# A change to a kernel

A Trainium2 kernel in Tile. Each change is traced through the code before it is run; then its result is given, and at the end why.

## The inputs

From the reference program:

~~~python
D_MODEL = 1024
BATCH = 1
SEQ = 512
DEPTH = 2
D_MIX = D_MODEL
HEAD_DIM = 64
DIFF_HEADS = D_MIX // 256
DIFF_QK_DIM = HEAD_DIM
DIFF_V_DIM = 2 * HEAD_DIM
DSA_HEADS = D_MIX // 256
DSA_DIM = HEAD_DIM
IDX_HEADS = D_MIX // 128
IDX_DIM = HEAD_DIM
FOX_HEADS = D_MIX // 256
FOX_DIM = HEAD_DIM
DIFF_WIDTH = DIFF_HEADS * DIFF_V_DIM
DSA_WIDTH = DSA_HEADS * DSA_DIM
FOX_WIDTH = FOX_HEADS * FOX_DIM
DSA_TOPK_MAX = 256
Q_BLOCK = 128
ROPE_THETA = 10000.0
LN_EPS = 1e-5
SUBLN_EPS = 1e-5
NEG_INF = -1e30
DEEPNORM_ALPHA = (2 * DEPTH) ** 0.25
DEEPNORM_BETA = (8 * DEPTH) ** -0.25
IDX_WEIGHT_SCALE = (IDX_HEADS * IDX_DIM) ** -0.5
VALUE_COLS = ('diff_v', 'dsa_v', 'fox_v')
IN_WIDTH = sum(n for _, n in IN_SPLITS)
GRID_W = 64
CTX_LEN = 256
N_MIXERS = 3
N_HEADS = 16
N_KV_HEADS = 4
HEAD_DIM_2 = D_MODEL // N_HEADS
Q_PER_KV = N_HEADS // N_KV_HEADS
QKV_DIM = (N_HEADS + 2 * N_KV_HEADS) * HEAD_DIM_2
ATTN_SCALE = HEAD_DIM_2 ** -0.5
BLOCK_Q = 128
WINDOW = 128
def setup_inputs(seed=0):
    out = dict(first_inputs(seed))
    for name, value in second_inputs(seed + 1).items():
        if name != "x":
            out[name + "_2"] = value
    return out
def setup_inputs(seed=0):
    import zlib
    import numpy as np
    out = dict(_drawn_inputs(seed))
    spreads = {}
    factors = {'b_f': 36.799,
     'lam_q1': 3.129,
     'lam_k1': 3.135,
     'lam_q2': 3.63,
     'g_subln': 8.0,
     'g_attn_2': 6.941,
     'sink_a_2': 8.0,
     'gq_b_2': 8.0,
     'gk_b_2': 8.0,
     'b_group_2': 4.978,
     'b_router_2': 7.699}
    for name, (base, spread) in spreads.items():
        noise = np.random.default_rng([zlib.crc32(name.encode()), seed]).standard_normal(out[name].shape)
        drawn = base * np.exp(spread * noise) if base else spread * noise
        out[name] = __import__('jax').numpy.asarray(drawn.astype(out[name].dtype))
    for name, factor in factors.items():
        out[name] = (out[name] * factor).astype(out[name].dtype)
    return out
~~~

## The kernel

This version passes the check below. Parts that the changes do not touch are left out, as marked.

~~~python
import math
from contextlib import ExitStack, nullcontext
import numpy as np
import concourse.bass as bass
import concourse.tile as tile
from concourse import mybir
from concourse.bass import ds
from concourse.masks import make_identity
F32 = mybir.dt.float32
F32R = mybir.dt.float32r
BF = mybir.dt.bfloat16
I32 = mybir.dt.int32
AF = mybir.ActivationFunctionType
ALU = mybir.AluOpType
AX = mybir.AxisListType
ET = mybir.EngineType
PSUM = bass.MemoryType.PSUM
DRAM = bass.MemoryType.DRAM
P = 128
S = 512
CT = 256
D = 1024
NT = S // P
NE = 32
FH = 512
NL = 2
# ... lines 27 to 30 left out
ALPHA = float((2 * NL) ** 0.25)
CAP = 96
SPC = NE * CAP // P
NPG = 11
# ... lines 35 to 40 stand in the diff
C_DQ, C_DK, C_DV, C_SQ, C_SK, C_SV, C_IQ, C_IK, C_IW, C_FQ, C_FK, C_FV, C_FF, C_GT = (
    0, 512, 1024, 1536, 1792, 1856, 1920, 2432, 2496, 2504, 2760, 3016, 3272, 3276)
def host_tables():
    f32 = np.float32
    t = np.arange(S)
# ... lines 46 to 63 left out
class WStream:
# ... lines 65 to 67 left out
        self.tiles = []
# ... lines 69 to 72 left out
    def ahead(self, n):
        while len(self.tiles) < min(len(self.specs), self.used + n) and len(self.tiles) != self.stop:
            self.tiles.append(self.k.load_granule(*self.specs[len(self.tiles)][1:]))
# ... lines 76 to 81 left out
        self.tiles[self.used] = None
        self.used += 1
        return t
    def stop_after(self, key):
        self.stop = max(i for i, x in enumerate(self.specs) if x[0] == key) + 1
class Kernel:
    def __init__(self, nc, tc, ctx, a):
        self.nc, self.tc, self.a = nc, tc, a
        pool = lambda n, **k: ctx.enter_context(tc.tile_pool(name=n, bufs=1, **k))
        self.cp = pool("cp")
        self.wk = pool("wk")
        self.pg = pool("pgs")
        self.ps = ExitStack()
        ctx.enter_context(self.ps)
        self.psum(False)
        self.dp = pool("dp", space=DRAM)
        self.back = []
        self.pend = None
        self.alone, self.other = True, None
        self.ws = WStream(self)
        self.consts()
    def w4(self, name="w4", dt=F32, shape=(P, 1024)):
        return self.wk.tile(list(shape), dt, name=name, tag="w4", bufs=4)
    def w2(self, name="w2", dt=F32, shape=(P, 512)):
        return self.wk.tile(list(shape), dt, name=name, tag="w2", bufs=6)
    def pt(self, which, name, dt=F32):
        return self.wk.tile([P, 1536], dt, name=name, tag=which, bufs=2)
    def raw(self):
        return self.wk.tile([P, 4, 256], F32, name="raw", tag="raw", bufs=3)
    def sm(self, n, name="sm", dt=F32):
        if n <= 16:
            return self.wk.tile([P, n], dt, name=name, tag="sm", bufs=32)
        return self.wk.tile([P, n], dt, name=name, tag="sml", bufs=12)
    def page(self, shape, dt=F32, name="pg"):
        assert int(np.prod(shape)) <= 2048
        return self.pg.tile([P] + list(shape), dt, name=name, tag="pg", bufs=NPG)
    def wpage(self, shape, dt, name):
        return self.pg.tile([P] + list(shape), dt, name=name, tag="W", bufs=NW)
# ... lines 120 to 123 left out
    def mm(self):
        if not self.alone or not self.wide:
            return self.pp.tile([P, 512], F32, name="mm", tag="mm", bufs=1 if self.wide else 2)
        if self.other is None:
            t = self.sc()
            self.other = t[:, 512:]
            return t[:, :512]
        t, self.other = self.other, None
        return t
    def sc(self):
        return self.pp.tile([P, 1024], F32, name="sc", tag="sc", bufs=2)
    def sc2(self, n):
        if not self.wide:
            return [self.pp.tile([P, 512], F32, name="sc", tag="sc", bufs=3)[:, :n] for _ in range(2)]
        t = self.sc()
        return [t[:, 512 * m:512 * m + n] for m in range(2)]
    def set_alone(self, on):
        self.alone, self.other = on, None
    def av(self):
        return self.pp.tile([P, 512], F32, name="av", tag="av", bufs=1)
    def ta(self):
        return self.pp.tile([P, 512], F32, name="ta", tag="ta", bufs=2)
    def consts(self):
        nc, cp, a = self.nc, self.cp, self.a
        self.ident = cp.tile([P, P], F32, name="ident")
# ... lines 149 to 156 left out
        nc.gpsimd.affine_select(self.trib, self.onesb, pattern=[[1, P]], base=-1, channel_multiplier=-1,
                                compare_op=ALU.is_ge, fill=0.0)
        self.trif = cp.tile([P, P], F32, name="trif")
        nc.gpsimd.affine_select(self.trif, self.onesf, pattern=[[1, P]], base=0, channel_multiplier=-1,
                                compare_op=ALU.is_ge, fill=0.0)
# ... lines 162 to 164 left out
        nc.gpsimd.affine_select(self.maskf, z, pattern=[[-1, P]], base=0, channel_multiplier=1,
                                compare_op=ALU.is_ge, fill=NEG)
# ... lines 167 to 169 left out
        nc.gpsimd.affine_select(ml, z, pattern=[[1, P]], base=0, channel_multiplier=-1,
                                compare_op=ALU.is_ge, fill=NEG)
        self.maskl = cp.tile([P, P], BF, name="maskl")
        nc.vector.tensor_copy(self.maskl, ml)
        self.io = cp.tile([P, P], F32, name="io")
        nc.gpsimd.iota(self.io, pattern=[[1, P]], base=0, channel_multiplier=0, allow_small_or_imprecise_dtypes=True)
# ... lines 176 to 181 left out
        nc.gpsimd.iota(rid, pattern=[[0, 1]], base=0, channel_multiplier=1, allow_small_or_imprecise_dtypes=True)
# ... lines 183 to 194 left out
        self.nc.gpsimd.tensor_tensor(out, in_, self.nhalf.to_broadcast([P, n]), op=ALU.pow)
    def touch(self, t, late):
        self.nc.gpsimd.tensor_copy(t[0:1, 0:1], late[0:1, 0:1])
    def after(self, box):
        return self.tc.issue_after(box["last"].ins) if box else nullcontext()
# ... lines 200 to 203 left out
    def bg(self, n):
        pri = self.tc.cur_priority
        self.tc.cur_priority = pri + BACK
        while n > 0 and self.back:
            try:
                next(self.back[0])
                n -= 1
            except StopIteration:
                self.back.pop(0)
        self.tc.cur_priority = pri
    def load_granule(self, parts, n, eng):
        nc = self.nc
        rw = self.raw()
        for src, p0, p1, o, wd in parts:
            nc.sync.dma_start(rw[p0:p1, :, o:o + wd], src)
        g = self.wpage([2, 4, 256], F32R, "W")
        hi = g[:, 0, :, :n]
        nc.scalar.copy(hi, rw[:, :, :n])
        (nc.vector if eng else nc.gpsimd).tensor_tensor(g[:, 1, :, :n], rw[:, :, :n], hi.bitcast(F32), op=ALU.subtract)
        return g
    def plan_w(self, key, w, cols, both=False):
        for kh in range(2):
            parts, o = [], 0
            for c0, wd in cols:
                parts.append((w[kh * 512:(kh + 1) * 512, c0:c0 + wd].rearrange("(k p) c -> p k c", p=P), 0, P, o, wd))
                o += wd
            self.ws.plan(key, parts, o, both and kh)
    def gran_mm(self, ps, xh, xl, sl, g, kh, c0, n, first, last):
# ... lines 232 to 237 left out
    def chunk_units(self, key, xh, xl, ntl, n, consume, gate=None, fine=False):
        gs = [self.ws.take(key) for _ in range(2)]
        for u in range(ntl // 2):
# ... lines 241 to 248 left out
            late = consume(u, ps)
# ... lines 250 to 253 left out
        for _ in self.chunk_units(*args):
            self.bg(4)
    def col_units(self, key, xh, xl, ntok, consume, gate=None):
        nc = self.nc
        gs = [self.ws.take(key) for _ in range(2)]
        for h in range(2):
# ... lines 260 to 267 left out
            late = consume(h, ps)
# ... lines 269 to 272 left out
        for _ in self.col_units(*args):
            self.bg(4)
    def pipeline(self, units, fill=None, bg=2, ada=0):
# ... lines 276 to 293 left out
    def split_evac(self, hi, lo, ps, scale=None):
# ... lines 295 to 301 left out
    def alloc_T(self, n, name):
        if n == CT:
            return [self.page([8, n], F32R, name=name) for _ in range(2)]
        return [Pair(*(self.page([4, n], F32R, name=name) for _ in range(2))) for _ in range(2)]
# ... lines 306 to 315 left out
    def stack(self, srcs, u, hi, lo, scale=None):
# ... lines 317 to 325 left out
    def rope(self, ps, u, nh, out, dup=False):
# ... lines 327 to 352 left out
        nm = self.sm(2, "nm")
# ... lines 354 to 372 left out
        ps = self.mm()
# ... lines 374 to 379 left out
        W = self.a["w_in"][l]
# ... lines 381 to 390 left out
        for nme, base in (("dq", C_DQ), ("dk", C_DK), ("dv", C_DV), ("gt", C_GT)):
# ... lines 392 to 425 left out
        def rope_units(key, dst, p0, scl, gate=None):
# ... lines 427 to 432 left out
        def gate_units(cs, gm, gate=None):
# ... lines 434 to 526 left out
        st = {"done": -1}
# ... lines 528 to 552 left out
        xT = None if last else self.alloc_T(S, "xT")
# ... lines 554 to 585 left out
                        end["last"] = nc.tensor.matmul(av[64 * m:64 * m + 64, j, :], value_of(j, m, kb),
                                                       w["pt"][:, m, kb, :], start=(kb == 0), stop=(kb == i),
                                                       tile_position=(0, 64 * m))
# ... lines 589 to 612 left out
        ps = self.out_mm(wos, mT[0], mT[1], t)
        r = rr[t // 2][:, t % 2, hf * 512:(hf + 1) * 512]
        self.nc.vector.scalar_tensor_tensor(r, r, ALPHA, ps, op0=ALU.mult, op1=ALU.add)
    def layer_norm(self, t, r, gb, xT):
        nc = self.nc
        st = self.sm(12, "st").rearrange("p (a b) -> p a b", b=6)
# ... lines 619 to 658 left out
                    nc.tensor.matmul(av[:, h, :], w["pt"][:, kb, :], vp[:, kb, h * P:(h + 1) * P],
                                     start=(kb == 0), stop=(kb == i))
# ... lines 661 to 695 left out
        ps = self.ta()
# ... lines 697 to 703 left out
        hi = self.w2("ch", F32R)
        lo = self.w2("cl", F32R)
# ... lines 706 to 715 left out
    def ada_prep(self):
        nc, a = self.nc, self.a
        cs = self.sm(16, "cs").rearrange("p (k r) -> p k r", r=2)
# ... lines 719 to 726 left out
    def ada_steps(self):
        nc, a = self.nc, self.a
        order = [(l, g, hh) for l in range(NL) for g in range(12) for hh in range(2)]
        tiles = {}
        def load(n):
            if n >= len(order) or n >= self.ada_end:
                return
            l, g, hh = order[n]
            w = a["w_ada_2"][l].rearrange("(p k) c -> p k c", k=8)
            c0 = g * 512 + hh * 256
            tiles[n] = []
            for kh in range(2):
                t = self.w4("ada", F32, (P, 4, 256))
                nc.sync.dma_start(t, w[:, 4 * kh:4 * kh + 4, c0:c0 + 256])
                tiles[n].append(t)
        def finish(l, g, s, b):
            cs = slice(g * 512, g * 512 + 512)
            ps = self.mm()[0:2, :]
            nc.tensor.matmul(ps, self.fr[:, 0:2], s, start=True, stop=True)
            nc.vector.tensor_tensor(b, ps, b, op=ALU.add)
            nc.gpsimd.dma_start(self.mods[l][0:2, cs], b)
        fin = None
        for n, (l, g, hh) in enumerate(order):
# ... lines 750 to 758 left out
            ps = self.mm()[:, :256]
# ... lines 760 to 763 left out
            nc.scalar.copy(s[:, hh * 256:hh * 256 + 256], ps)
            if fin:
                fin()
                fin = None
            if hh == 1:
                fin = lambda l=l, g=g, s=s, b=b: finish(l, g, s, b)
            yield
# ... lines 771 to 777 stand in the diff
        else:
            pgx = self.page([2, D], F32, name="mod")
            m = [pgx[:, x, :] for x in range(2)]
        for x in range(2):
# ... lines 782 to 792 stand in the diff
        ss = self.sm(1, "ss")
        nc.scalar.activation(junk, x, AF.Square, accum_out=ss)
        ve = self.sm(1, "ve")
        nc.vector.tensor_scalar(ve, ss, 1.0 / D, 1e-6, op0=ALU.mult, op1=ALU.add)
# ... lines 797 to 808 stand in the diff
            for c in range(4):
                for kh in range(2):
                    parts = []
                    for e in range(2):
                        r0 = kh * 512 + e * 256
                        parts.append((Wo[r0:r0 + 256, 256 * c:256 * c + 256].rearrange("(k p) c -> p k c", p=64),
                                      64 * e, 64 * e + 64, 0, 256))
                    self.ws.plan(key, parts, 256, kh)
# ... lines 817 to 819 left out
        def q(r, cs):
# ... lines 821 to 858 left out
        nc.vector.tensor_reduce(ss, sq, axis=AX.X, op=ALU.add)
# ... lines 860 to 865 left out
    def kv_units(self, l, r, xT, ntl, kc, vv, fine=False):
        nc = self.nc
        ctx = r == 1
        off = 512 if ctx else 0
        def use_k(u, ps):
            kt = self.w2("kt").rearrange("p (t d) -> p t d", t=2)
            src = ps
            if l == 1:
                kn = kt if ctx else self.w2("kn").rearrange("p (t d) -> p t d", t=2)
                self.qk_norm(ps, 4, self.gk, kn)
                src = kn
            if not ctx:
                for tt in range(2):
                    self.rope2(src[:, tt, :], 2 * u + tt, 4, kt[:, tt, :].rearrange("p (h d) -> p h d", d=64))
            elif l == 0:
                nc.scalar.copy(kt, ps)
            return lambda: self.stack([kt[:, :, 0:128], kt[:, :, 128:256]], u, kc[0][:, :, off:], kc[1][:, :, off:], None)
        def use_v(u, ps):
            o = 4 if ctx else 0
            nc.scalar.copy(vv[:, o + 2 * u:o + 2 * u + 2, :], ps)
        yield from self.chunk_units((l, "k", r), xT[0], xT[1], ntl, 256, use_k, None, fine)
        yield from self.chunk_units((l, "v", r), xT[0], xT[1], ntl, 256, use_v, None, fine)
    def q_units(self, l, cs, xT, raw, fine=False):
        nc = self.nc
        for c in cs:
            rw = raw(c)
            def use(u, ps, rw=rw):
                src = ps
                if l == 1:
                    src = self.w2("qn").rearrange("p (t d) -> p t d", t=2)
                    self.qk_norm(ps, 4, self.gq, src)
                for tt in range(2):
                    nc.scalar.copy(rw[:, 2 * u + tt], src[:, tt, :].rearrange("p (e h d) -> p h e d", e=2, d=64))
            yield from self.chunk_units((l, "q", 0, c), xT[0], xT[1], NT, 256, use, None, fine)
# ... lines 900 to 931 left out
    def attend(self, c, j, i, qp, lat, kc, vv, box, avs, ns, end, done):
        nc = self.nc
        G = c // 2
# ... lines 935 to 991 left out
                    end["last"] = nc.tensor.matmul(box["av"][64 * e:64 * e + 64, x, :], vv[:, kb, g * 64:(g + 1) * 64],
                                                   w["pt"][:, e * nb + b, :], start=(b == 0), stop=(b == nb - 1),
                                                   tile_position=(0, 64 * e))
# ... lines 995 to 998 left out
        ps = self.out_mm(wos, mT[0], mT[1], t)
# ... lines 1000 to 1003 left out
        for _ in range(n):
# ... lines 1005 to 1007 left out
    def block2_attn(self, l, raw, first, kc, vv, more):
        nc, a = self.nc, self.a
        halves = [[None, None], [None, None]]
# ... lines 1011 to 1015 left out
        def store(c, j, n, sl):
            G, k = c // 2, 2 * (c % 2) + j
            def f(av):
# ... lines 1019 to 1022 left out
                hi, lo = halves[0][G], halves[1][G]
# ... lines 1024 to 1042 left out
        rr, wos, st = [None] * 2, [], {"done": -1}
# ... lines 1044 to 1052 left out
        def out(t):
            if t == 0:
                wos.extend(self.ws.take((l, "wo", 0)) for _ in range(4))
                st["gt"] = self.w4("gta")
                self.mod_row(st["gt"], l, 0, 2)
            if t % 2 == 0:
                rr[t // 2] = self.page([2, D], F32, name="rr")
                self.touch(rr[t // 2][:, 0, :], prep[3, 1][0][0][:, 0, :].bitcast(F32))
                nc.sync.dma_start(rr[t // 2], self.xs[t * P:(t + 2) * P, :].rearrange("(t p) d -> p t d", p=P))
            self.out2(t, 0, mT, wos, st["gt"], rr[t // 2][:, t % 2, 0:512])
        def fill():
            subs = [(c, j) for c in range(4) for j in range(2)]
# ... lines 1065 to 1070 stand in the diff
                    make(*subs[nxt])
                    nxt += 1
                if x >= 24 and t < NT and st["done"] >= t:
                    out(t)
# ... lines 1075 to 1080 left out
        wos2 = [self.ws.take((l, "wo", 0)) for _ in range(4)]
# ... lines 1082 to 1108 left out
    def ctx_out(self, l, mT):
        nc, a = self.nc, self.a
        xt = [self.w4("xc") for _ in range(2)]
# ... lines 1112 to 1114 left out
        for hf in range(2):
            gt = self.w2("gtc")
# ... lines 1117 to 1140 left out
        self.eid = self.cp.tile([P, 6, 2], F32, name="eid", tag="eid")
        self.pie = self.cp.tile([P, 6, 2], F32, name="pie", tag="pie")
        self.base = self.cp.tile([P, NE], F32, name="base", tag="base")
        nc.gpsimd.iota(self.base, pattern=[[CAP, NE]], base=0, channel_multiplier=0, allow_small_or_imprecise_dtypes=True)
        self.ixs = self.cp.tile([P, 2 * SPC], F32, name="ixs", tag="ixs")
# ... lines 1146 to 1149 left out
        ts = nc.vector.tensor_scalar
        si = self.sm(2, "si", I32)
        sp = self.sm(4, "sp", I32)
# ... lines 1153 to 1170 left out
    def ffn_in(self, l, r, t, xt, xstore):
        nc, a = self.nc, self.a
        tt, ts, stt = nc.vector.tensor_tensor, nc.vector.tensor_scalar, nc.vector.scalar_tensor_tensor
# ... lines 1174 to 1179 left out
        else:
            pgx = self.page([2, D], F32, name="hf")
            h, hT = pgx[:, 0, :], pgx[:, 1, :]
# ... lines 1183 to 1185 left out
        if hT is None:
            hT = self.pt("pt", "hfT")[:, :D]
        hT = hT.rearrange("p (k c) -> p k c", c=P)
# ... lines 1189 to 1194 left out
        ps = self.ta()[:, :40]
# ... lines 1196 to 1198 left out
        tt(lg, ps, self.br, op=ALU.add)
# ... lines 1200 to 1213 left out
        ef = self.eid[:, t, :]
# ... lines 1215 to 1222 left out
        tt(Ob, O[0], O[1], op=ALU.add)
        stt(dn, e2, 1.0, gs, op0=ALU.add, op1=ALU.mult)
# ... lines 1225 to 1228 left out
        nc.tensor.matmul(pf[:, 0:NE], self.trib, Ob, start=True, stop=True)
        nc.tensor.matmul(pf[:, NE:], self.onesb, Ob, start=True, stop=True)
        pos, jk, slot, big = self.sm(32, "pos"), self.sm(32, "jk"), self.sm(2, "slot"), self.sm(2, "big")
        tt(pos, self.base, pf[:, 0:NE], op=ALU.add)
        tt(self.base, self.base, pf[:, NE:], op=ALU.add)
        for j in range(2):
            stt(jk, O[j], 1.0, pos, op0=ALU.mult, op1=ALU.mult, accum_out=slot[:, j:j + 1])
        pie = self.pie[:, t, :]
        stt(pie, ef, -float(CAP), slot, op0=ALU.mult, op1=ALU.add)
        ts(big, pie, float(CAP), BIG, op0=ALU.is_ge, op1=ALU.mult)
        tt(slot, slot, big, op=ALU.add)
        yield
# ... lines 1241 to 1253 stand in the diff
        T = nt * P
        NOV = min(31, 2 * T // P + (2 * T) // (4 * CAP) + 1)
        wg, wu, wd = a["w_gate_2"][l], a["w_up_2"][l], a["w_down_2"][l]
        order = iter([(nm, e, w, h) for e in range(NE) for nm, w in (("g", wg), ("u", wu), ("d", wd)) for h in range(2)])
        pgs, seq = {}, [0]
        tt, ts, stt = nc.vector.tensor_tensor, nc.vector.tensor_scalar, nc.vector.scalar_tensor_tensor
        red = nc.vector.tensor_reduce
        B = lambda ap, sh: ap.to_broadcast([P] + list(sh))
        def load(n):
            for _ in range(n):
                nx = next(order, None)
                if nx is None:
                    return
                nm, e, w, h = nx
                if seq[0] % (NPG + NW) < NPG:
                    t = self.page([2048], F32, name="we")
                else:
                    t = self.wpage([2048], F32, "we")
                if seq[0] < NPG + NW:
                    self.touch(t, late[0 if seq[0] < NPG else 1])
                seq[0] += 1
                nc.sync.dma_start(t, w[e].rearrange("(p k) f -> p (k f)", p=P)[:, h * 2048:(h + 1) * 2048])
                pgs[nm, e, h] = t
        def gather(x, col):
# ... lines 1278 to 1285 stand in the diff
            hT = self.pt("p", "hT")[:, :D].rearrange("p (k c) -> p k c", c=P)
            for hb in range(2):
                tr = self.ta().rearrange("p (k c) -> p k c", c=P)
                for j in range(4):
                    nc.tensor.transpose(tr[:, j, :], xt[:, hb * 4 + j::8], self.ident)
                nc.vector.tensor_copy(hT[:, hb * 4:hb * 4 + 4, :], tr)
            return hT
        def project(nm, ps, hT, units, ks):
            for k in ks:
                for (c0, w, e) in units:
                    wt = pgs[nm, e, k // 4].rearrange("p (k f) -> p k f", k=4)
                    nc.tensor.matmul(ps[c0:c0 + w, :], hT[:, k, c0:c0 + w], wt[:, k % 4, :], start=(k == 0),
                                     stop=(k == 7), tile_position=pos_(w, c0))
        def gated(gu):
            s = self.w2("s")
            nc.scalar.activation(s, gu[0], AF.Silu)
            tt(s, s, gu[1], op=ALU.mult)
            return s
        def turn_s(s):
            tr = self.ta().rearrange("p (k c) -> p k c", c=P)
            for j in range(4):
                nc.tensor.transpose(tr[:, j, :], s[:, j::4], self.ident)
# ... lines 1308 to 1314 stand in the diff
                for j in range(4):
                    for (c0, w, e) in units:
# ... lines 1317 to 1329 stand in the diff
        xts = [self.w4(f"xg{i}") for i in range(2)]
        for x_ in xts:
# ... lines 1332 to 1338 stand in the diff
        cmx = self.sm(1, "cmx")
        cmi = self.cp.tile([P, 1], I32, name="cmi", tag="cmi")
        tt(cnt, self.base, eb, op=ALU.subtract)
        red(cmx, cnt, axis=AX.X, op=ALU.max)
        nc.vector.tensor_copy(cmi, cmx)
        load(NPG + NW)
        units = [[(c0, 32, (q * P + c0) // CAP) for c0 in range(0, P, 32)] for q in range(SPC)]
        for q in range(2):
            gather(xts[q], ixx[:, q:q + 1])
        hT = turn(xts[0])
        gu = self.sc2(512)
        at = 0
        for q in range(SPC):
            more = q + 1 < SPC
            project("g", gu[0], hT, units[q], range(at, 8))
            if more:
                hTn = turn(xts[(q + 1) % 2])
                if q + 2 < SPC:
                    gather(xts[q % 2], ixx[:, q + 2:q + 3])
            project("u", gu[1], hT, units[q], range(8))
            s = gated(gu)
            if more:
                gun = self.sc2(512)
            early = more and all(("g", u[2], 1) in pgs for u in units[q + 1])
            if early:
                project("g", gun[0], hTn, units[q + 1], range(0, 2))
            aT = turn_s(s)
# ... lines 1366 to 1452 stand in the diff
        self.xcs = self.dp.tile([CT, D], F32, name="xcs")
        self.hd = self.dp.tile([S + CT, D], F32, name="hd")
        self.yb = self.dp.tile([2 * (S + CT), D], F32, name="yb")
        self.mods = [self.dp.tile([2, 6 * D], F32, name=f"mods{l}") for l in range(NL)]
        self.tok = self.cp.tile([P, 6, 2], F32, name="tok")
        nc.gpsimd.iota(self.tok, pattern=[[2 * P, 6], [1, 2]], base=1, channel_multiplier=2,
                       allow_small_or_imprecise_dtypes=True)
# ... lines 1460 to 1463 left out
        xT = self.alloc_T(S, "xT")
# ... lines 1465 to 1470 left out
        for l in range(NL):
            self.ada_end = 24 * (l + 1)
            xT = self.block1_layer(l, xT, l == NL - 1)
            if upto == l + 1:
                return self.dump(self.xs)
        self.ada_end = 48
        for _ in self.adag:
# ... lines 1478 to 1480 left out
        self.gq = self.cp.tile([P, 64], F32, name="gq")
        self.gk = self.cp.tile([P, 64], F32, name="gk")
        nc.gpsimd.dma_start(self.gq, a["gq_b_2"][0].partition_broadcast(P))
        nc.gpsimd.dma_start(self.gk, a["gk_b_2"][0].partition_broadcast(P))
# ... lines 1485 to 1493 stand in the diff
            self.pend = f
        def emit(gen):
            for _ in gen:
                pass
        self.psum(True)
        kc, vv = kvt()
        self.moe_setup(0)
        m = self.mod_pair(0, 1, 0, a["g_attn_2"][0], True)
        cT = self.alloc_T(CT, "cT")
        for t in range(2):
            xt = self.pt("p", "xt")[:, :D]
# ... lines 1505 to 1512 left out
        xT = self.alloc_T(S, "xT")
        for t in range(NT):
            xt = self.pt("p", "xt")[:, :D]
# ... lines 1516 to 1518 left out
        pgs = []
        def raw(c):
            if c // 2 == len(pgs):
                pgs.append(self.page([2, NT, 2, 2, 64], F32, name="qraw"))
            return pgs[c // 2][:, c % 2]
        def begin(raw):
            rot = self.q_rope(raw(0))
            return self.q_prep(raw(0), rot, 0), rot
        def proj():
            yield from self.q_units(0, range(1), xT, raw, True)
            yield from self.kv_units(0, 0, xT, NT, kc, vv, True)
            yield from self.q_units(0, range(1, 4), xT, raw, True)
        self.pipeline(self.ctx_units(0, kc, vv, qm), proj())
        self.flush()
        self.ws.stop_after((0, "wo", 0))
        late = self.block2_attn(0, raw, begin(raw), kc, vv, self.ctx_out(0, qm))
# ... lines 1535 to 1549 stand in the diff
            return self.dump(self.xs)
        kc, vv = kvt()
        self.moe_setup(1)
        raws = {}
        def raw1(c):
# ... lines 1555 to 1570 stand in the diff
                nc.sync.dma_start(gf[0], a["g_final_2"].partition_broadcast(P))
        def fin1(r, t, xt, xr):
            j = self.pt("pt", "junk")[:, :D]
            rs = self.rms(xt, j)
            nc.vector.scalar_tensor_tensor(xt, xt, rs, gf[0], op0=ALU.mult, op1=ALU.mult)
            nc.sync.dma_start(a["out"][0, t * P:(t + 1) * P, :], xt)
        self.moe(1, late, beg1, fin1)
# ... lines 1578 to 1604 left out
~~~

## The check

Each version is built for the chip and then run in the instruction-level simulator with its race detector on. The run must end, and the outputs must be finite and agree with the reference within bounds. A version can fail by a data race, a semaphore race, a deadlock, NaN or inf, wrong values, a read of memory that it has not written, or a refusal by the build. The simulator fills memory that was never written with NaN and refuses most reads of bytes that still belong to an earlier tile. Tile gives a tile its slot at its first write; tiles of one tag take their slots in the order in which the code first writes them, while other ready work may be reordered; a deadlock over slots is found when the kernel is built.

## Change 1, to the kernel above

~~~diff
--- before.py
+++ after.py
@@ -35,6 +35,7 @@
 NW = 4
 LOOK = 4
 BACK = 400
+AHEAD = 4
 BG1 = 2
 BG2 = 2
 BIG = 1.0e6
@@ -771,7 +772,7 @@
         fin()
     def mod_row(self, dst, l, r, i):
         self.nc.sync.dma_start(dst, self.mods[l][r:r + 1, i * D:(i + 1) * D].rearrange("o d -> (o d)").partition_broadcast(P))
-    def mod_pair(self, l, r, i, g, small=False, late=None):
+    def mod_pair(self, l, r, i, g, small=False, late=None, gt=None):
         nc = self.nc
         if small:
             m = [self.w4("mod") for _ in range(2)]
@@ -782,11 +783,17 @@
             if late is not None:
                 self.touch(m[x], late)
             self.mod_row(m[x], l, r, i + 1 - x)
-        gt = self.pt("pt", "gain")[:, :D]
-        if late is not None:
-            self.touch(gt, late)
-        nc.sync.dma_start(gt, g.partition_broadcast(P))
-        nc.vector.scalar_tensor_tensor(m[0], m[0], 1.0, gt, op0=ALU.add, op1=ALU.mult)
+        defer = gt is not None
+        if g is not None:
+            if not defer:
+                gt = self.pt("pt", "gain")[:, :D]
+            if late is not None:
+                self.touch(gt, late)
+            nc.sync.dma_start(gt, g.partition_broadcast(P))
+        fold = lambda: nc.vector.scalar_tensor_tensor(m[0], m[0], 1.0, gt, op0=ALU.add, op1=ALU.mult)
+        if defer:
+            return m, fold
+        fold()
         return m
     def rms(self, x, junk):
         nc = self.nc
@@ -797,12 +804,12 @@
         r = self.sm(1, "rstd")
         self.rsqrt(r, ve, 1)
         return r
-    def norm_mod(self, dst, x, m):
+    def norm_mod(self, dst, x, m, pool=False):
         nc = self.nc
         r = self.rms(x, dst)
         for c in (slice(0, 512), slice(512, 1024)):
             nc.vector.scalar_tensor_tensor(dst[:, c], x[:, c], r, m[0][:, c], op0=ALU.mult, op1=ALU.mult)
-            nc.vector.tensor_tensor(dst[:, c], dst[:, c], m[1][:, c], op=ALU.add)
+            (nc.gpsimd if pool and c.start else nc.vector).tensor_tensor(dst[:, c], dst[:, c], m[1][:, c], op=ALU.add)
     def plan_block2(self, l):
         Wq, Wo = self.a["w_qkv_2"][l], self.a["w_o_2"][l]
         def wo(key):
@@ -1065,6 +1072,8 @@
             nxt, t = 1, 0
             for x in range(len(seq) + 8):
                 next(more, None)
+                if x == 2:
+                    self.clear(self.yb, NT + CT // P if l == 0 else NT)
                 if x in (4, 12, 20):
                     rot[(x + 4) // 8] = self.q_rope(raw((x + 4) // 8))
                 if nxt < 8 and ((x % 4 == 1 and x < 24) or x == 24):
@@ -1241,13 +1250,15 @@
         product = self.onehots(slot, t, SPC, self.tok, r == 0 and t < NT - 1)
         yield
         tt(self.ixs, self.ixs, product(), op=ALU.add)
-    def to_index(self, ixs, iy, ixx, n):
+    def to_index(self, ixs, iy, ixx, isc, n):
         nc = self.nc
         emp = self.sm(32, "emp")[:, :n]
         nc.vector.tensor_scalar(emp, ixs, 0.0, BIG, op0=ALU.is_equal, op1=ALU.mult)
         nc.vector.scalar_tensor_tensor(emp, ixs, -1.0, emp, op0=ALU.add, op1=ALU.add)
         nc.vector.tensor_copy(iy, emp)
         nc.vector.tensor_scalar(ixx, iy, 1, None, op0=ALU.arith_shift_right)
+        for x, op in enumerate((ALU.is_lt, ALU.is_ge)):
+            nc.vector.tensor_scalar(isc[:, x, :n], emp, 2.0 * S, None, op0=op)
     def moe(self, l, late, begin, finish):
         nc, a = self.nc, self.a
         nt = NT if l == NL - 1 else NT + CT // P
@@ -1278,8 +1289,8 @@
             nc.gpsimd.indirect_dma_start(out=x, out_offset=None, in_=self.hd[:T, :],
                                          in_offset=bass.IndirectOffsetOnAxis(ap=col, axis=0),
                                          bounds_check=T - 1, oob_is_err=False)
-        def scatter(y, col):
-            nc.gpsimd.indirect_dma_start(out=self.yb[:2 * T, :], out_offset=bass.IndirectOffsetOnAxis(ap=col, axis=0),
+        def scatter(y, col, dst):
+            nc.gpsimd.indirect_dma_start(out=dst[:2 * T, :], out_offset=bass.IndirectOffsetOnAxis(ap=col, axis=0),
                                          in_=y, in_offset=None, bounds_check=2 * T - 1, oob_is_err=False)
         pos_ = lambda w, c0: (0, c0) if w < P else None
         def turn(xt):
@@ -1308,7 +1319,20 @@
             aT = self.w2("aT").rearrange("p (k c) -> p k c", c=P)
             nc.vector.tensor_copy(aT, tr)
             return aT
-        def down(aT, units, wcol):
+        def gate(isc):
+            halves = (slice(0, 512), slice(512, 1024))
+            if nt == NT:
+                return [gts[0][:, c] for c in halves]
+            g = [self.w2("gate") for _ in halves]
+            for x, c in zip(g, halves):
+                ts(x, gts[0][:, c], isc[:, 0:1], None, op0=ALU.mult)
+                stt(x, gts[1][:, c], isc[:, 1:2], x, op0=ALU.mult, op1=ALU.add)
+            return g
+        def evac(yt, Y, nh, wcol, g):
+            ys = slice(nh * 512, (nh + 1) * 512)
+            stt(yt[:, ys], Y, wcol, g[nh], op0=ALU.mult, op1=ALU.mult)
+            return yt[:, ys], ys
+        def down(aT, units, wcol, g, split=None):
             yt = self.pt("pt", "yt")[:, :D]
             self.set_alone(False)
             for nh, Y in enumerate((self.mm(), self.av())):
@@ -1317,13 +1341,84 @@
                         wt = pgs["d", e, j // 2].rearrange("p (k f) -> p k f", k=2)
                         nc.tensor.matmul(Y[c0:c0 + w, :], aT[:, j, c0:c0 + w], wt[:, j % 2, nh * 512:(nh + 1) * 512],
                                          start=(j == 0), stop=(j == 3), tile_position=pos_(w, c0))
-                ys = slice(nh * 512, (nh + 1) * 512)
-                if nt > NT:
-                    nc.scalar.activation(yt[:, ys], Y, AF.Copy, scale=wcol)
-                else:
-                    stt(yt[:, ys], Y, wcol, gts[0][:, ys], op0=ALU.mult, op1=ALU.mult)
+                y, ys = evac(yt, Y, nh, wcol, g)
+                if split is not None:
+                    hi, lo = split[nh]
+                    nc.scalar.copy(hi, y)
+                    tt(lo, y, hi.bitcast(F32), op=ALU.subtract)
             self.set_alone(True)
             return yt
+        def overflow():
+            NB = -(-(T - CAP) // P)
+            thr = self.w2("thr")[:, :NE * NB].rearrange("p (e b) -> p e b", b=NB)
+            nc.gpsimd.iota(thr, pattern=[[0, NE], [P, NB]], base=CAP, channel_multiplier=0,
+                           allow_small_or_imprecise_dtypes=True)
+            tt(thr, B(cnt[:, :, None], (NE, NB)), thr, op=ALU.is_gt)
+            nov, ov0 = self.sm(32, "nov"), self.sm(33, "ov0")
+            red(nov, thr, axis=AX.X, op=ALU.add)
+            nc.vector.memset(ov0[:, 0:1], 0.0)
+            for e in range(NE):
+                tt(ov0[:, e + 1:e + 2], ov0[:, e:e + 1], nov[:, e:e + 1], op=ALU.add)
+            ixo = self.cp.tile([P, 64], F32, name="ixo", tag="ixo")
+            nc.vector.memset(ixo, 0.0)
+            for t in range(nt):
+                o1, jk, slot, big = self.sm(32, "o1"), self.sm(32, "jk"), self.sm(2, "slot"), self.sm(2, "big")
+                for j in range(2):
+                    ts(o1, self.io[:, 0:NE], self.eid[:, t, j:j + 1], None, op0=ALU.is_equal)
+                    stt(jk, o1, float(P), ov0[:, 0:NE], op0=ALU.mult, op1=ALU.mult, accum_out=slot[:, j:j + 1])
+                stt(slot, slot, -float(CAP), self.pie[:, t, :], op0=ALU.add, op1=ALU.add)
+                ts(big, self.pie[:, t, :], float(CAP), BIG, op0=ALU.is_lt, op1=ALU.mult)
+                tt(slot, slot, big, op=ALU.max)
+                tt(ixo[:, :2 * NOV], ixo[:, :2 * NOV], self.onehots(slot, t, NOV, self.tok, True)(), op=ALU.add)
+            oy, ox = (self.cp.tile([P, 32], I32, name=n_, tag=n_) for n_ in ("oy", "ox"))
+            iso = self.cp.tile([P, 2, 32], F32, name="iso", tag="iso")
+            self.to_index(ixo[:, :NOV], oy[:, :NOV], ox[:, :NOV], iso, NOV)
+            ef = self.sm(32, "ef")
+            for o in range(0, NOV, 16):
+                n = min(16, NOV - o)
+                ct = self.w2("ct")[:, :n * NE].rearrange("p (o e) -> p o e", e=NE)
+                tt(ct, B(ov0[:, None, 1:], (n, NE)), B(self.io[:, o:o + n, None], (n, NE)), op=ALU.is_le)
+                red(ef[:, o:o + n], ct, axis=AX.X, op=ALU.add)
+            ts(ef[:, :NOV], ef[:, :NOV], float(NE - 1), None, op0=ALU.min)
+            et = self.cp.tile([P, 32], I32, name="et", tag="et")
+            nc.vector.tensor_copy(et[:, :NOV], ef[:, :NOV])
+            nc.vector.tensor_copy(et[:, 31:32], ov0[:, NE:NE + 1])
+            m2 = nc.values_load(et[0:1, 31:32], min_val=0, max_val=NOV)
+            with self.tc.For_i(0, m2, 1) as b:
+                e = nc.values_load(et[0:1, ds(b, 1)], engines=[ET.SP], min_val=0, max_val=NE - 1)
+                def piece(w, j):
+                    t = self.raw().rearrange("p a b -> p (a b)")
+                    nc.sync.dma_start(t, w[ds(e, 1)].rearrange("o (p k) f -> p (o k f)", p=P)[:, j * 1024:(j + 1) * 1024])
+                    return t
+                cx = self.sm(2, "cx", I32)
+                nc.vector.tensor_copy(cx[:, 0:1], ox[:, ds(b, 1)])
+                nc.vector.tensor_copy(cx[:, 1:2], oy[:, ds(b, 1)])
+                cw, cs = self.sm(1, "cw"), self.sm(2, "cs")
+                nc.vector.tensor_copy(cw, ixo[:, ds(b + NOV, 1)])
+                for x in range(2):
+                    nc.vector.tensor_copy(cs[:, x:x + 1], iso[:, x, ds(b, 1)])
+                xo = self.raw().rearrange("p a b -> p (a b)")
+                nc.vector.memset(xo, 0.0)
+                gather(xo, cx[:, 0:1])
+                hT, gu = turn(xo), self.sc2(512)
+                for ps, w in zip(gu, (wg, wu)):
+                    for j in range(4):
+                        t = piece(w, j)
+                        for k in range(2):
+                            nc.tensor.matmul(ps, hT[:, 2 * j + k, :], t[:, k * 512:(k + 1) * 512],
+                                             start=(j + k == 0), stop=(j + k == 4))
+                aT = turn_s(gated(gu))
+                self.set_alone(False)
+                Ys = (self.mm(), self.av())
+                for j in range(4):
+                    t = piece(wd, j)
+                    for nh in range(2):
+                        nc.tensor.matmul(Ys[nh], aT[:, j, :], t[:, nh * 512:(nh + 1) * 512], start=(j == 0), stop=(j == 3))
+                yt, g = self.pt("pt", "yt")[:, :D], gate(cs)
+                for nh in range(2):
+                    evac(yt, Ys[nh], nh, cw, g)
+                self.set_alone(True)
+                scatter(yt, cx[:, 1:2], self.yb)
         gts = {r: self.w4("gtf") for r in range(2 if nt > NT else 1)}
         for r in gts:
             self.mod_row(gts[r], l, r, 5)
@@ -1332,7 +1427,8 @@
             nc.gpsimd.memset(x_, 0.0)
         iy = self.cp.tile([P, 32], I32, name="iy", tag="iy")
         ixx = self.cp.tile([P, 32], I32, name="ixx", tag="ixx")
-        self.to_index(self.ixs[:, :SPC], iy[:, :SPC], ixx[:, :SPC], SPC)
+        isc = self.cp.tile([P, 2, 32], F32, name="isc", tag="isc")
+        self.to_index(self.ixs[:, :SPC], iy[:, :SPC], ixx[:, :SPC], isc, SPC)
         eb = self.sm(32, "eb")
         nc.gpsimd.iota(eb, pattern=[[CAP, NE]], base=0, channel_multiplier=0, allow_small_or_imprecise_dtypes=True)
         cnt = self.cp.tile([P, NE], F32, name="cnt", tag="cnt")
@@ -1366,87 +1462,58 @@
             if early:
                 project("g", gun[0], hTn, units[q + 1], range(2, 4))
             at = 4 if early else 0
-            yt = down(aT, units[q], self.ixs[:, SPC + q:SPC + q + 1])
-            load(6 * len({u[2] for u in units[q]} - ({units[q + 1][0][2]} if more else set())))
-            scatter(yt, iy[:, q:q + 1])
-            if more:
-                hT, gu = hTn, gun
-            if q == SPC - 3:
-                rows = {}
-                for t in range(0, nt, 2):
-                    xr = self.xs[t * P:(t + 2) * P, :] if t < NT else self.xcs
-                    rows[t // 2] = self.page([2, D], F32, name="xr")
-                    nc.sync.dma_start(rows[t // 2], xr.rearrange("(t p) d -> p t d", p=P))
-                    begin(t // NT, rows[t // 2][:, 0, :])
-        m = nc.values_load(cmi[0:1, 0:1], min_val=0, max_val=T)
-        with self.tc.If(m > CAP):
-            NB = -(-(T - CAP) // P)
-            thr = self.w2("thr")[:, :NE * NB].rearrange("p (e b) -> p e b", b=NB)
-            nc.gpsimd.iota(thr, pattern=[[0, NE], [P, NB]], base=CAP, channel_multiplier=0,
-                           allow_small_or_imprecise_dtypes=True)
-            tt(thr, B(cnt[:, :, None], (NE, NB)), thr, op=ALU.is_gt)
-            nov, ov0 = self.sm(32, "nov"), self.sm(33, "ov0")
-            red(nov, thr, axis=AX.X, op=ALU.add)
-            nc.vector.memset(ov0[:, 0:1], 0.0)
-            for e in range(NE):
-                tt(ov0[:, e + 1:e + 2], ov0[:, e:e + 1], nov[:, e:e + 1], op=ALU.add)
-            ixo = self.cp.tile([P, 64], F32, name="ixo", tag="ixo")
-            nc.vector.memset(ixo, 0.0)
-            for t in range(nt):
-                o1, jk, slot, big = self.sm(32, "o1"), self.sm(32, "jk"), self.sm(2, "slot"), self.sm(2, "big")
-                for j in range(2):
-                    ts(o1, self.io[:, 0:NE], self.eid[:, t, j:j + 1], None, op0=ALU.is_equal)
-                    stt(jk, o1, float(P), ov0[:, 0:NE], op0=ALU.mult, op1=ALU.mult, accum_out=slot[:, j:j + 1])
-                stt(slot, slot, -float(CAP), self.pie[:, t, :], op0=ALU.add, op1=ALU.add)
-                ts(big, self.pie[:, t, :], float(CAP), BIG, op0=ALU.is_lt, op1=ALU.mult)
-                tt(slot, slot, big, op=ALU.max)
-                tt(ixo[:, :2 * NOV], ixo[:, :2 * NOV], self.onehots(slot, t, NOV, self.tok, True)(), op=ALU.add)
-            oy, ox = (self.cp.tile([P, 32], I32, name=n_, tag=n_) for n_ in ("oy", "ox"))
-            self.to_index(ixo[:, :NOV], oy[:, :NOV], ox[:, :NOV], NOV)
-            ct = self.pt("p", "ct")[:, :NOV * NE].rearrange("p (o e) -> p o e", e=NE)
-            tt(ct, B(ov0[:, None, 1:], (NOV, NE)), B(self.io[:, :NOV, None], (NOV, NE)), op=ALU.is_le)
-            ef = self.sm(32, "ef")
-            red(ef[:, :NOV], ct, axis=AX.X, op=ALU.add)
-            ts(ef[:, :NOV], ef[:, :NOV], float(NE - 1), None, op0=ALU.min)
-            et = self.cp.tile([P, 32], I32, name="et", tag="et")
-            nc.vector.tensor_copy(et[:, :NOV], ef[:, :NOV])
-            nc.vector.tensor_copy(et[:, 31:32], ov0[:, NE:NE + 1])
-            m2 = nc.values_load(et[0:1, 31:32], min_val=0, max_val=NOV)
-            with self.tc.For_i(0, m2, 1) as b:
-                e = nc.values_load(et[0:1, ds(b, 1)], engines=[ET.SP], min_val=0, max_val=NE - 1)
-                for nm, w in (("g", wg), ("u", wu), ("d", wd)):
-                    for h in range(2):
-                        t = self.page([2048], F32, name="we")
-                        nc.sync.dma_start(t, w[ds(e, 1)].rearrange("o (p k) f -> p (o k f)", p=P)[:, h * 2048:(h + 1) * 2048])
-                        pgs[nm, -1, h] = t
-                cx = self.sm(2, "cx", I32)
-                nc.vector.tensor_copy(cx[:, 0:1], ox[:, ds(b, 1)])
-                nc.vector.tensor_copy(cx[:, 1:2], oy[:, ds(b, 1)])
-                cw = self.sm(1, "cw")
-                nc.vector.tensor_copy(cw, ixo[:, ds(b + NOV, 1)])
-                gather(xts[0], cx[:, 0:1])
-                one = [(0, P, -1)]
-                hT, gu = turn(xts[0]), self.sc2(512)
-                for x in range(2):
-                    project("gu"[x], gu[x], hT, one, range(8))
-                scatter(down(turn_s(gated(gu)), one, cw), cx[:, 1:2])
-        ys = []
-        for t in range(nt):
-            ys.append(self.page([2, 1024], F32, name="y"))
-            nc.sync.dma_start(ys[t], self.yb[2 * t * P:2 * (t + 1) * P, :].rearrange("(p c) d -> p c d", c=2))
+            g = gate(isc[:, :, q])
+            if not more:
+                sp = self.pt("p", "ysp", F32R)
+                split = [(sp[:, 0:512], sp[:, 1024:1536]), (sp[:, 512:1024], ohs[:, 1024:1536])]
+            yt = down(aT, units[q], self.ixs[:, SPC + q:SPC + q + 1], g, None if more else split)
+            if not more:
+                break
+            load(6 * len({u[2] for u in units[q]} - {units[q + 1][0][2]}))
+            scatter(yt, iy[:, q:q + 1], self.yb)
+            hT, gu = hTn, gun
+            if q == SPC - 2:
+                m = nc.values_load(cmi[0:1, 0:1], min_val=0, max_val=T)
+                with self.tc.If(m > CAP):
+                    overflow()
+                rows, ys = {}, []
+                for r in range(2 if nt > NT else 1):
+                    ts_ = range(NT) if r == 0 else range(NT, nt)
+                    for t in ts_[::2]:
+                        xr = self.xs[t * P:(t + 2) * P, :] if t < NT else self.xcs
+                        rows[t // 2] = self.page([2, D], F32, name="xr")
+                        nc.sync.dma_start(rows[t // 2], xr.rearrange("(t p) d -> p t d", p=P))
+                    begin(r, rows[0][:, 0, :], xts[0])
+                    for t in ts_:
+                        ys.append(self.page([2, D], F32, name="y"))
+                        nc.sync.dma_start(ys[t], self.yb[2 * t * P:2 * (t + 1) * P, :].rearrange("(p c) d -> p c d", c=2))
+                self.ws.stop = None
+                self.ws.ahead(AHEAD)
+                tf = self.sm(16, "tf")
+                nc.vector.tensor_copy(tf[:, 0:1], ixx[:, SPC - 1:SPC])
+                ohs = self.pt("p", "oh", F32R)
+                oh = ohs[:, :nt * P].rearrange("p (t c) -> p t c", c=P)
+                for t in range(nt):
+                    ts(tf[:, 1 + t:2 + t], tf[:, 0:1], -float(t * P), None, op0=ALU.add)
+                    ts(oh[:, t, :], self.io, tf[:, 1 + t:2 + t], None, op0=ALU.is_equal)
         for t in range(nt):
             r = 0 if t < NT else 1
             xr = self.xs[t * P:(t + 1) * P, :] if r == 0 else self.xcs[(t - NT) * P:(t - NT + 1) * P, :]
-            y, xt = ys[t], rows[t // 2][:, t % 2, :]
-            if nt > NT:
-                nc.gpsimd.tensor_tensor(y[:, 0, :], y[:, 0, :], y[:, 1, :], op=ALU.add)
-                for c in (slice(0, 512), slice(512, 1024)):
-                    tt(y[:, 0, c], y[:, 0, c], gts[r][:, c], op=ALU.mult)
-                    tt(xt[:, c], xt[:, c], y[:, 0, c], op=ALU.add)
-            else:
+            ps, y = self.sc(), ys[t]
+            nc.gpsimd.tensor_tensor(y[:, 0, :], y[:, 0, :], y[:, 1, :], op=ALU.add)
+            for nh, c in enumerate((slice(0, 512), slice(512, 1024))):
                 for x in range(2):
-                    tt(xt, xt, y[:, x, :], op=ALU.add)
-            finish(r, t if r == 0 else t - NT, xt, xr)
+                    nc.tensor.matmul(ps[:, c], oh[:, t, :], split[nh][x], start=(x == 0), stop=False)
+                nc.tensor.matmul(ps[:, c], self.ident, y[:, 0, c], start=False, stop=True)
+            row = rows[t // 2][:, t % 2, :]
+            self.mark = {"last": tt(row, row, ps, op=ALU.add)}
+            finish(r, t if r == 0 else t - NT, row, xr)
+    def clear(self, dst, nt):
+        z = self.w2("zero")
+        self.nc.vector.memset(z, 0.0)
+        for t in range(nt):
+            self.nc.sync.dma_start(dst[2 * t * P:2 * (t + 1) * P, :].rearrange("(p r) (c d) -> p (r c) d", p=P, d=512),
+                                   z[:, None, :].to_broadcast([P, 4, 512]))
     def run(self, upto=99):
         nc, a = self.nc, self.a
         self.xs = self.dp.tile([S, D], F32, name="xs")
@@ -1485,9 +1552,9 @@
         nc.gpsimd.dma_start(self.sink, a["sink_a_2"][0].partition_broadcast(P))
         nc.vector.tensor_scalar(self.nsink, self.sink, -1.0, None, op0=ALU.mult)
         kvt = lambda: ([self.page([2, 768], F32R, name="kc") for _ in range(2)], self.page([6, 256], F32, name="vv"))
-        def normed(dst, t, xt, m):
+        def normed(dst, t, xt, m, pool=False):
             h = self.pt("pt", "h")[:, :D]
-            self.norm_mod(h, xt, m)
+            self.norm_mod(h, xt, m, pool)
             return lambda: self.transpose_split(h, dst, t)
         def defer(f):
             self.flush()
@@ -1535,15 +1602,16 @@
         if upto == 3:
             return self.dump(self.xs)
         st = {}
-        def beg0(r, late):
-            if r not in st:
-                st[r] = [self.mod_pair(1, r, 0, a["g_attn_2"][1], False, late), None]
+        def beg0(r, late, spare):
+            st[r] = [*self.mod_pair(1, r, 0, None if r else a["g_attn_2"][1], False, late, spare), None]
         def fin0(r, t, xt, xr):
-            if st[r][1] is None:
-                st[r][1] = self.alloc_T(S if r == 0 else CT, "xT")
+            if st[r][2] is None:
+                with self.after(self.mark):
+                    st[r][1]()
+                st[r][2] = self.alloc_T(S if r == 0 else CT, "xT")
             if r == 0:
                 nc.sync.dma_start(xr, xt)
-            defer(normed(st[r][1], t, xt, st[r][0]))
+            defer(normed(st[r][2], t, xt, st[r][0], True))
         self.moe(0, late, beg0, fin0)
         self.flush()
         if upto == 4:
@@ -1555,16 +1623,16 @@
             if c not in raws:
                 raws[c] = self.w4("qraw", F32, (P, NT, 2, 2, 64))
             return raws[c]
-        emit(self.q_units(1, range(1), st[0][1], raw1))
-        emit(self.kv_units(1, 0, st[0][1], NT, kc, vv))
+        emit(self.q_units(1, range(1), st[0][2], raw1))
+        emit(self.kv_units(1, 0, st[0][2], NT, kc, vv))
         first = begin(raw1)
-        emit(self.kv_units(1, 1, st[1][1], 2, kc, vv))
+        emit(self.kv_units(1, 1, st[1][2], 2, kc, vv))
         self.flush()
-        late = self.block2_attn(1, raw1, first, kc, vv, self.q_units(1, range(1, 4), st[0][1], raw1, True))
+        late = self.block2_attn(1, raw1, first, kc, vv, self.q_units(1, range(1, 4), st[0][2], raw1, True))
         if upto == 5:
             return self.dump(self.xs)
         gf = {}
-        def beg1(r, late):
+        def beg1(r, late, spare):
             if not gf:
                 gf[0] = self.w4("gfin")
                 self.touch(gf[0], late)
~~~

### Trace

1. The diff, in its order.
- `AHEAD = 4` is a new constant.
- `mod_pair` can take `gt` from the caller and return a deferred `fold`.
- `norm_mod` can put the second half's add on GpSimd.
- `block2_attn` calls `self.clear(self.yb, ...)` at `x == 2`.
- `to_index` also writes two masks, `isc[:, x, :n]`.
- `scatter` takes its destination.
- `gate`, `evac` and `down` apply the gate before the scatter. `down` can also write an F32R hi/lo pair.
- `overflow` keeps its index work, takes 4 KiB `raw` pieces for weights, and runs at `q == SPC - 2`.
- The last group of 128 slots is not scattered. One-hot matmuls add it in PSUM tag `sc`.
- `beg0`/`fin0` use `st[r][2]`, `xts[0]` as the gain buffer, and `self.mark`.

2. `mod_pair`: is the gain there for both streams? `begin(r, rows[0][:, 0, :], xts[0])` runs for r=0 with `g` set, so `xts[0]` gets the gain DMA. For r=1, `g` is None and `defer` is true, so its fold reads the same bytes. Is `xts[0]` free? SPC = 32·96/128 = 24. At q=21, `turn(xts[22 % 2])` reads it, and `q + 2 = 23` gathers into `xts[1]`. At q=22 `turn(xts[1])` runs and no gather follows. The overflow path gathers into `xo`. The last reader of `xts[0]` is therefore earlier in the code, and Tile orders the overwrite. `w4` holds two `gtf` and two `xg`, four of four. In layer 1 it holds one, two and `gfin`, again four.

3. `norm_mod`: the GpSimd branch needs `c.start` nonzero, hence columns 512 to 1023. `dst` is `h` in SBUF and `m[1]` is a page in SBUF. No PSUM operand reaches GpSimd.

4. `clear`: 256 rows split as `(p r)` with p=128 give r=2, and c=2. The destination is [128, 4, 512], as is the broadcast source. Layer 0 clears 6 tiles, 1536 rows, the whole of `yb`. Layer 1 clears 1024 rows, and the final reads reach row 1024. Unscattered rows thus read zero. The layer 1 clear follows layer 0's `ys` reads in the code on the same DRAM tile, a dependency Tile tracks. The scatters likewise follow the clear.

5. `to_index`: `emp` is 2·token+choice. Context tokens start at 512, so indices start at 1024 = 2.0·S and select `gts[1]`. Empty slots hold 999999 and select `gts[1]` too, with zero weight and finite data because the `xg` buffers are memset. `isc[:, :, q]` is [P, 2], and q ≤ 23 lies within the 24 columns written. In layer 1 `gate` returns slices of `gts[0]`.

6. `evac`: `stt(yt, Y, wcol, g)` has one PSUM tensor, a pointer scalar and one SBUF tensor. The Trainium skill's page on PSUM limits VectorE to one PSUM tensor input, and this respects that.

7. Overflow indices: NOV is min(31, 12+4+1)=17 in layer 0 and 8+2+1=11 in layer 1. `ct` takes 16·32=512 columns, then 32, within a `w2` tile. `iso` has 32 columns. `cs` is copied in two columns.

8. Overflow weights: the row of `wg` per partition is 8·512=4096 elements. Piece j is 1024 of them, k=2j and 2j+1, and `hT[:, 2 * j + k, :]` matches. `start` holds only at j=k=0; `stop` at j+k=4 holds only for j=3, k=1. For `wd`, piece j is row j of 4, with 1024 columns. `xo` is memset before the gather, so skipped indices leave zeros. Only one piece is consumed per step with three `raw` slots.

9. Does the overflow block strangle PSUM? At q=22 `gun` holds one `sc` slot with chunks 0 to 3 accumulated. `gu` of q=22 was last read by `gated`. The one-hot products use `ta`, and then `self.sc2(512)` uses the other slot. `mm` and `av` were read out by q=22's `down`. The groups lie in other banks, so `gun`'s bits survive.

10. Tag `p`, two slots: at q=22 `hT(22)` and `hT(23)` are live. Overflow's `hT` takes the slot of `hT(22)`, and then `ohs` takes it. `sp` is first written in q=23's `down`, after both projects have read `hT(23)`. `oh` uses at most 768 columns, and the second lo half is `ohs[:, 1024:1536]`, disjoint. `sp` uses 0:512, 512:1024 and 1024:1536, also disjoint.

11. Pages: weight sequences 180 to 191 modulo 15 are 0 to 11, so experts 30 and 31 hold all 11 `pg` slots and one `W` slot. The new first writes are three rows, a mod page, four `y`, a mod page and two `y`: 11. They wait for q=23's weight reads. Can q=23 wait on them? Its inputs are `hT`, `xts[1]`'s content, weights, `iy`, gates, `sp` and `ohs`; none comes from those pages. The last three weight loads are traced at q=22 before the `If`: 15+6·29=189, then 192. No cycle appears.

12. After that `alloc_T` wants four pages for the latent and two for the context. The six `y` pages are released by identity matmuls and row adds, which use `sc`, not `h`. Six pages come free without the deferred transposes, and the row pages follow. The two-slot `pt` tag holds `h(0)` and `h(1)`; `h(2)` waits for transpose 0, which those releases allow. No loop closes there.

13. `ws.ahead(AHEAD)`: four granules want four `W` slots. Three are free after expert 29 and the fourth after expert 31's last down read. Where `stop` was reset before, and what `take` does, stand in left-out lines.

14. Last group: `tf` is token minus 128t; `oh[p, t, c]` is one where it equals c. As the stationary operand it sums slots into token rows, and a token in both experts 30 and 31 sums twice as it should. Empty slots carry 499999 and match none. `oh`, hi and lo are all written as F32R. Each half of `ps` is one bank: start at x=0, x=1 continues, and the identity stops it. The F32 identity matmul ends the same group.

15. `fin0`: `self.mark` is set before `finish`. The fold at t=0 and t=4 precedes `normed`, which reads `m[0]`. Every `st[...]` reader now uses index 2 for `xT`.

16. Space: `isc` and `iso` add 256 bytes each per partition. Growth is small and the constants' total cannot be formed.

17. Weighing: no fault has been followed to its end. The riskiest new access is the read of `yb` rows that no scatter writes, closed by `self.clear(self.yb, ...)`. The next is the page turnover around q=22, closed by q=23's independence from the new pages. The remaining doubt lies in scheduling around the mid-loop `If` and in left-out lines. The forecast is that the version passes.

Verdict before the run: it passes the check (chance of passing: 77 in 100).

### Result

The version passed the check.

## Why change 1 passed

A near version deadlocked:

~~~text
DeadlockException: Deadlock detected!
Tile ixs_18708 (needed by I-18709, InstMemset from kernel.py::1154) is waiting for a slot of tag 'ixs' (without tag= or offset=, a tile's tag is its name) of pool 'cp' (bufs=1); all of that tag's slots are held by ixs_8934.
Tile yt_18435 (needed by I-18454, InstTensorScalarPtr from kernel.py::1332) is waiting for a slot of tag 'pt' of pool 'wk' (bufs=2); all of that tag's slots are held by gain_18331, gain_18349.
[cut]
~~~

From that version to this one (the hunks that bear on the fault; 8 others are left out):

~~~diff
--- before.py
+++ after.py
@@ -775,5 +773,5 @@
     def mod_row(self, dst, l, r, i):
         self.nc.sync.dma_start(dst, self.mods[l][r:r + 1, i * D:(i + 1) * D].rearrange("o d -> (o d)").partition_broadcast(P))
-    def mod_pair(self, l, r, i, g, small=False, late=None, defer=False):
+    def mod_pair(self, l, r, i, g, small=False, late=None, gt=None):
         nc = self.nc
         if small:
@@ -786,8 +784,11 @@
                 self.touch(m[x], late)
             self.mod_row(m[x], l, r, i + 1 - x)
-        gt = self.pt("pt", "gain")[:, :D]
-        if late is not None:
-            self.touch(gt, late)
-        nc.sync.dma_start(gt, g.partition_broadcast(P))
+        defer = gt is not None
+        if g is not None:
+            if not defer:
+                gt = self.pt("pt", "gain")[:, :D]
+            if late is not None:
+                self.touch(gt, late)
+            nc.sync.dma_start(gt, g.partition_broadcast(P))
         fold = lambda: nc.vector.scalar_tensor_tensor(m[0], m[0], 1.0, gt, op0=ALU.add, op1=ALU.mult)
         if defer:
@@ -1480,11 +1484,14 @@
                         rows[t // 2] = self.page([2, D], F32, name="xr")
                         nc.sync.dma_start(rows[t // 2], xr.rearrange("(t p) d -> p t d", p=P))
-                    begin(r, rows[ts_[0] // 2][:, 0, :])
+                    begin(r, rows[0][:, 0, :], xts[0])
                     for t in ts_:
                         ys.append(self.page([2, D], F32, name="y"))
                         nc.sync.dma_start(ys[t], self.yb[2 * t * P:2 * (t + 1) * P, :].rearrange("(p c) d -> p c d", c=2))
+                self.ws.stop = None
+                self.ws.ahead(AHEAD)
                 tf = self.sm(16, "tf")
                 nc.vector.tensor_copy(tf[:, 0:1], ixx[:, SPC - 1:SPC])
-                oh = self.pt("p", "oh", F32R)[:, :nt * P].rearrange("p (t c) -> p t c", c=P)
+                ohs = self.pt("p", "oh", F32R)
+                oh = ohs[:, :nt * P].rearrange("p (t c) -> p t c", c=P)
                 for t in range(nt):
                     ts(tf[:, 1 + t:2 + t], tf[:, 0:1], -float(t * P), None, op0=ALU.add)
@@ -1597,7 +1603,6 @@
             return self.dump(self.xs)
         st = {}
-        def beg0(r, late):
-            if r not in st:
-                st[r] = [*self.mod_pair(1, r, 0, a["g_attn_2"][1], False, late, True), None]
+        def beg0(r, late, spare):
+            st[r] = [*self.mod_pair(1, r, 0, None if r else a["g_attn_2"][1], False, late, spare), None]
         def fin0(r, t, xt, xr):
             if st[r][2] is None:
~~~

The easiest place to break was the `pt` tag, which has two slots. At q=22 `begin` runs for r=0 and r=1, and both folds are deferred to `fin0`. In the near version `mod_pair` took `gt = self.pt("pt", "gain")` for each stream, so `gain_18331` and `gain_18349` held both slots. The `yt` of q=23, written by `evac`, comes next. Its products feed the one-hot matmuls and the row add. The folds that release the gains are traced after that add, under `self.after(self.mark)`. That closes the cycle in the message: `yt_18435` waits for `pt`, held by the two gains. The `ixs_18708` entry is likely downstream, the next layer's memset behind the stalled one.

Here `begin(r, rows[0][:, 0, :], xts[0])` hands in a `w4` buffer. `turn(xts[0])` at q=21 was its last gather reader, and `if not defer` skips the `pt` tile. `None if r else ...` loads the gain once for both folds, so `yt` finds a slot. The deciding rule comes from the message and the code: a first write waits for a slot of its tag, and a slot held until a later fold cannot be freed by work that needs that slot.

The trace in hindsight. The forecast was right. Step 2 came nearest: it showed `xts[0]` idle after q=21 and shared by both folds, but did not say that this keeps the gains out of `pt`. Step 11 asked whether q=23 can wait and listed its inputs without `yt`'s `pt` slot, the slot the near version blocked.
Step 11 is false, in two details. Step 11: "three rows, a mod page, four `y`, a mod page and two `y`". The code writes two rows, a mod page, four `y`, then one row, a mod page and two `y`; the total of 11 stands. The same step also lists `iy` among q=23's inputs, but the loop breaks before `scatter` at q=23, so q=23 does not read `iy`; the conclusion does not depend on it.
Step 9's one-hot products and step 13's `stop` and `take` rested on left-out lines. The pass settles the doubts about page turnover, the mid-loop `If` and the granules for the checker; chip behaviour was not run.

To carry over. When a change defers the last reader of a scratch tile, count that tag's slots against every first write that must happen before the deferred reader, including outputs and not only inputs.
